# A change to a kernel

A Trainium2 kernel in Tile. Each change is traced through the code before it is run; then its result is given, and at the end why.

## The inputs

From the reference program:

~~~python
D_MODEL = 1024
BATCH = 1
SEQ = 512
DEPTH = 4
CHUNK = 64
N_MIXERS = 3
N_GLA = (DEPTH + 2) // 3
N_MLA = (DEPTH + 1) // 3
N_CONV = DEPTH // 3
ALPHA = (2 * DEPTH) ** 0.25
BETA = (8 * DEPTH) ** -0.25
LN_EPS = 1e-5
RMS_EPS = 1e-6
PLE_DIM = 256
D_FF = 4 * D_MODEL
MAX_OFFSET = 4096
GLA_HEADS = 4
GLA_DK = D_MODEL // 2 // GLA_HEADS
GLA_DV = D_MODEL // GLA_HEADS
GLA_GATE_RANK = 16
GLA_TAU = 16.0
GLA_HK = GLA_HEADS * GLA_DK
GLA_HV = GLA_HEADS * GLA_DV
GLA_SPLITS = [GLA_HK, 2 * GLA_HK, 2 * GLA_HK + GLA_HV, 2 * GLA_HK + GLA_HV + D_MODEL]
GLA_IN = 2 * GLA_HK + GLA_HV + D_MODEL + GLA_GATE_RANK
MLA_HEADS = 8
MLA_NOPE = 128
MLA_ROPE = 64
MLA_V = 128
MLA_Q_RANK = 256
MLA_KV_RANK = 256
MLA_IN = MLA_Q_RANK + MLA_KV_RANK + MLA_ROPE
ROPE_BASE = 10000.0
Q_BLOCK = 128
CONV_WIDTH = 3
kernel_name = 'hybrid_gla_mla_shortconv_deepnorm_trunk'
~~~

The reference program's inputs, by name, type and shape:

~~~text
x: float32 [1, 512, 1024]
p: float32 [4, 1, 512, 256]
positions: int32 [1, 512]
gla_w_in: float32 [2, 1024, 3088]
gla_w_gate_up: float32 [2, 16, 512]
gla_b_gate: float32 [2, 512]
gla_norm_g: float32 [2, 256]
gla_w_out: float32 [2, 1024, 1024]
mla_w_in: float32 [1, 1024, 576]
mla_q_norm: float32 [1, 256]
mla_kv_norm: float32 [1, 256]
mla_w_uq: float32 [1, 256, 1536]
mla_w_ukv: float32 [1, 256, 2048]
mla_w_out: float32 [1, 1024, 1024]
conv_w_in: float32 [1, 1024, 3072]
conv_w: float32 [1, 3, 1024]
conv_w_out: float32 [1, 1024, 1024]
ln_g: float32 [4, 2, 1024]
ln_b: float32 [4, 2, 1024]
mlp_w1: float32 [4, 1024, 4096]
mlp_w2: float32 [4, 4096, 1024]
ple_w_gate: float32 [4, 1024, 1024]
ple_w_proj: float32 [4, 256, 1024]
~~~

## The kernel

This version passes the check below.

~~~python
import math
from contextlib import ExitStack
import numpy as np
import concourse.bass as bass
import concourse.tile as tile
from concourse import mybir
from concourse._compat import with_exitstack
F32 = mybir.dt.float32
F32R = mybir.dt.float32r
I32 = mybir.dt.int32
AF = mybir.ActivationFunctionType
ALU = mybir.AluOpType
AX = mybir.AxisListType
ENG = mybir.EngineType
P = 128
T = 512
NT = T // P
D = 1024
KB = D // P
DEPTH = 4
ALPHA = (2 * DEPTH) ** 0.25
LN_EPS = 1e-5
RMS_EPS = 1e-6
GH = 4
TAU = 16.0
AHEAD = 1
LEVELS = (64, 32, 16, 8, 4, 2, 1)
MH = 8
NEG = -1.0e30
MAGIC = 12582912.0
PIECE = 512
def _pieces(x, bits, n):
    out = []
    for _ in range(n - 1):
        s = 2.0 ** (bits - 1 - math.floor(math.log2(abs(x))))
        c = math.floor(x * s) / s
        out.append(c)
        x -= c
    out.append(float(np.float32(x)))
    return out
@with_exitstack
def trunk(ctx: ExitStack, tc: tile.TileContext, I: dict, out: bass.AP, layers=range(DEPTH)):
    nc = tc.nc
    V, A, G, PE, SP = nc.vector, nc.scalar, nc.gpsimd, nc.tensor, nc.sync
    wraw = ctx.enter_context(tc.tile_pool(name="wraw", bufs=2))
    wspl = ctx.enter_context(tc.tile_pool(name="wspl", bufs=4))
    r8 = ctx.enter_context(tc.tile_pool(name="r8", bufs=10))
    xnp = ctx.enter_context(tc.tile_pool(name="xnp", bufs=4))
    t2 = ctx.enter_context(tc.tile_pool(name="t2", bufs=8))
    gbp = ctx.enter_context(tc.tile_pool(name="gbp", bufs=1))
    cp = ctx.enter_context(tc.tile_pool(name="cp", bufs=1))
    sm = ctx.enter_context(tc.tile_pool(name="sm", bufs=2))
    pp = ctx.enter_context(tc.tile_pool(name="pp", bufs=8, space=bass.MemoryType.PSUM))
    dp = ctx.enter_context(tc.tile_pool(name="dp", bufs=2, space=bass.MemoryType.DRAM))
    ctx.enter_context(tc.manual_schedule(engines={ENG.PE}))
    cnt = [0]
    def nm(s):
        cnt[0] += 1
        return f"{s}_{cnt[0]}"
    def ring(shape, dt=F32):
        return r8.tile(shape, dt, tag="r8", name=nm("r"))
    def tmp(dt=F32, shape=(P, T)):
        return t2.tile(list(shape), dt, tag="t2", name=nm("t"))
    def bank():
        return pp.tile([P, T], F32, tag="ps", name=nm("ps"))
    def small(n, tag, bufs=2):
        return sm.tile([P, n], F32, tag=tag, name=nm(tag), bufs=bufs)
    def f(ap):
        return ap.bitcast(F32)
    def split(h, l, src, pre=None):
        A.copy(h, src)
        return V.tensor_tensor(out=l, in0=src, in1=f(h), op=ALU.subtract)
    def wload(ap, n=2048):
        raw = wraw.tile([P, 2048], F32, tag="raw", name=nm("raw"))
        h = wspl.tile([P, 2048], F32R, tag="wh", name=nm("wh"))
        l = wspl.tile([P, 2048], F32R, tag="wl", name=nm("wl"))
        SP.dma_start(raw[:, :n], ap)
        for c in range(0, n, PIECE):
            split(h[:, c : c + PIECE], l[:, c : c + PIECE], raw[:, c : c + PIECE])
        return h, l
    def v3(pair, c):
        return tuple(t.rearrange("p (k c) -> p k c", c=c) for t in pair)
    def mm3(o, a, b, start, stop):
        (ah, al), (bh, bl) = a, b
        PE.matmul(o, ah, bh, start=start, stop=False)
        PE.matmul(o, ah, bl, start=False, stop=False)
        PE.matmul(o, al, bh, start=False, stop=stop)
    ident = cp.tile([P, P], F32, tag="ident", name="ident")
    masks = cp.tile([P, len(LEVELS) + 1, P], I32, tag="masks", name="masks")
    ones = cp.tile([P, P], F32R, tag="ones", name="ones")
    nhalf = cp.tile([P, 4], F32, tag="nhalf", name="nhalf")
    bgate = cp.tile([P, 2, 4], F32, tag="bgate", name="bgate")
    normg = cp.tile([P, 2, 2], F32, tag="normg", name="normg")
    convw = cp.tile([P, 3, KB], F32, tag="convw", name="convw")
    freq = cp.tile([P, 2], F32, tag="freq", name="freq")
    perm = cp.tile([P, P], F32R, tag="perm", name="perm")
    def load_constants():
        V.memset(nhalf, -0.5)
        V.memset(f(ones), 1.0)
        praw = tmp()[:, :P]
        for t, n in ((bgate, "gla_bg"), (ident, "c_ident"), (masks, "c_masks"), (normg, "gla_ng"), (convw, "conv_w"),
                     (freq, "c_freq"), (praw, "c_perm")):
            SP.dma_start(t, I[n])
        A.copy(perm, praw)
    pend = []
    def flush(n=None):
        k = len(pend) if n is None else min(n, len(pend))
        for _ in range(k):
            pend.pop(0)()
    def rstd_of(dst, src, n, scale, eps):
        V.tensor_scalar(out=dst, in0=src, scalar1=scale, scalar2=eps, op0=ALU.mult, op1=ALU.add)
        G.tensor_tensor(out=dst, in0=dst, in1=nhalf[:, :n], op=ALU.pow)
    def ln_half(z, st, hf):
        V.bn_stats(st[:, 6 * hf : 6 * hf + 6], z[:, hf * 512 : hf * 512 + 512])
    def ln_apply(z, st, gb):
        mv = small(2, "mv")
        V.bn_aggr(mv, st.rearrange("p (a b) -> p a b", b=6))
        rs = small(1, "rs")
        rstd_of(rs, mv[:, 1:2], 1, 1.0, LN_EPS)
        V.scalar_tensor_tensor(out=z, in0=z, scalar=mv[:, 0:1], in1=gb[:, 0, :], op0=ALU.subtract, op1=ALU.mult)
        V.scalar_tensor_tensor(out=z, in0=z, scalar=rs, in1=gb[:, 1, :], op0=ALU.mult, op1=ALU.add)
    def ln_tr(t, z, xh, xl):
        for c in range(2):
            ps = bank().rearrange("p (k q) -> p k q", q=P)
            for k in range(4):
                PE.transpose(ps[:, k, :], z[:, (c * 4 + k) * P : (c * 4 + k + 1) * P], ident)
            sl = slice(t * P, t * P + P)
            split(xh[c][:, :, sl], xl[c][:, :, sl], ps)
    def new_xT():
        xh = [ring([P, 4, T], F32R) for _ in range(2)]
        xl = [ring([P, 4, T], F32R) for _ in range(2)]
        return xh, xl
    def load_gb(i, j):
        gb = gbp.tile([P, 2, D], F32, tag="gb", name=nm("gb"))
        SP.dma_start(gb[:, 0, :], I["ln_g"][2 * i + j : 2 * i + j + 1, :].broadcast_to([P, D]))
        SP.dma_start(gb[:, 1, :], I["ln_b"][2 * i + j : 2 * i + j + 1, :].broadcast_to([P, D]))
        return gb
    def xk(x, k, sl=slice(None)):
        xh, xl = x
        return xh[k // 4][:, k % 4, sl], xl[k // 4][:, k % 4, sl]
    def stat_group(w, cb, x, nk=KB, sl=slice(None), o=None, hooks={}):
        ps = bank() if o is None else o
        for k in range(nk):
            if k in hooks:
                hooks[k]()
            c = slice(cb * P, cb * P + P)
            mm3(ps[:, sl], (w[0][:, k, c], w[1][:, k, c]), xk(x, k, sl), k == 0, k == nk - 1)
        return ps
    def nat_group(lhs, ws, t, hooks={}):
        ps = bank()
        n = len(ws) * 4
        for k in range(n):
            if k in hooks:
                hooks[k]()
            w = ws[k // 4]
            mm3(ps, lhs(k, t), (w[0][:, k % 4, :], w[1][:, k % 4, :]), k == 0, k == n - 1)
        return ps
    def add_norm(lhs, unit, xn, gb, scaled, pre=None):
        sts = [small(12, f"st{t}", 1) for t in range(NT)]
        new = []
        for hf in range(2):
            ws = [v3(wload(unit(hf, c)), 512) for c in range(2)]
            for t in range(NT):
                hk = pre(t) if hf == 0 and pre else {}
                if hf == 1 and t >= 2:
                    new = new or [new_xT()]
                    hk = {5: lambda t=t: ln_tr(t - 2, xn[t - 2], *new[0])}
                ps = nat_group(lhs, ws, t, hk)
                z = xn[t][:, hf * 512 : hf * 512 + 512]
                if scaled:
                    V.scalar_tensor_tensor(out=z, in0=z, scalar=ALPHA, in1=ps, op0=ALU.mult, op1=ALU.add)
                else:
                    V.tensor_tensor(out=z, in0=z, in1=ps, op=ALU.add)
                ln_half(xn[t], sts[t], hf)
                if hf == 1:
                    ln_apply(xn[t], sts[t], gb)
        return new[0]
    def out_proj(i, lhs, wname, j, xn, pre=None):
        return add_norm(lhs, lambda hf, c: I[wname][j, hf, c], xn, load_gb(i, 0), True, pre)
    def mlp(i, x, xn):
        def hidden_out(ps, hh, hl, fb):
            r = tmp()
            A.activation(r, ps, AF.Relu)
            A.activation(r, r, AF.Square)
            split(hh[:, fb, :], hl[:, fb, :], r)
        hid = {}
        def up(g):
            ws = [v3(wload(I["mlp_w1"][i, 2 * g + u]), 256) for u in range(2)]
            hh, hl = ring([P, 4, T], F32R), ring([P, 4, T], F32R)
            hid[g] = (hh, hl)
            if g > 0:
                for fb in range(4):
                    hidden_out(stat_group(ws[fb // 2], fb % 2, x), hh, hl, fb)
                return
            pss = [bank() for _ in range(4)]
            for half in range(2):
                for fb in range(4):
                    hk = {}
                    if half == 0 and fb in (1, 3):
                        hk = {2: lambda t=2 + fb // 2: ln_tr(t, xn[t], *x)}
                    stat_group(ws[fb // 2], fb % 2, x, sl=slice(half * 256, half * 256 + 256), o=pss[fb], hooks=hk)
                    if half == 1:
                        hidden_out(pss[fb], hh, hl, fb)
        def lhs_of(g):
            hs = [hid.pop(2 * g), hid.pop(2 * g + 1)]
            def lhs(k, t):
                s = slice(t * P, t * P + P)
                return tuple(h[:, k % 4, s] for h in hs[k // 4])
            return lhs
        def down(g):
            lhs = lhs_of(g)
            for hf in range(2):
                ws = [v3(wload(I["mlp_w2"][i, hf, 2 * g + c]), 512) for c in range(2)]
                for t in range(NT):
                    ps = nat_group(lhs, ws, t)
                    z = xn[t][:, hf * 512 : hf * 512 + 512]
                    if g == 0:
                        V.scalar_tensor_tensor(out=z, in0=z, scalar=ALPHA, in1=ps, op0=ALU.mult, op1=ALU.add)
                    else:
                        V.tensor_tensor(out=z, in0=z, in1=ps, op=ALU.add)
        up(0)
        up(1)
        for g in range(3):
            up(2 * g + 2)
            down(g)
            up(2 * g + 3)
        return add_norm(lhs_of(3), lambda hf, c: I["mlp_w2"][i, hf, 6 + c], xn, load_gb(i, 1), False)
    def ple(i, x, xn, last):
        pT = v3(wload(I["pT"][i], 1024), 512)
        wp = v3(wload(I["ple_proj"][i]), 1024)
        proj = [ring([P, 4, T]) for _ in range(2)]
        for db in range(KB):
            ps = bank()
            for k in range(2):
                c = slice(db * P, db * P + P)
                mm3(ps, (wp[0][:, k, c], wp[1][:, k, c]), (pT[0][:, k, :], pT[1][:, k, :]), k == 0, k == 1)
            A.copy(proj[db // 4][:, db % 4, :], ps)
            if db == 1:
                ln_tr(2, xn[2], *x)
            if db == 5:
                ln_tr(3, xn[3], *x)
        if not last:
            nh, nl = new_xT()
            xd = dp.tile([T, D], F32, tag="xd", name=nm("xd"))
        else:
            nh = nl = xd = None
        ins = None
        for db in range(KB):
            if db % 2 == 0:
                wg = v3(wload(I["ple_gate"][i, db // 2]), 256)
            xh, xl = xk(x, db)
            xs = tmp()
            V.tensor_tensor(out=xs, in0=f(xh), in1=f(xl), op=ALU.add)
            sg = tmp()
            if last and db == KB - 1:
                ps = bank()
                for q in range(2):
                    sl = slice(256 * q, 256 * q + 256)
                    stat_group(wg, db % 2, x, sl=sl, o=ps)
                for q in range(2):
                    sl = slice(256 * q, 256 * q + 256)
                    A.activation(sg[:, sl], ps[:, sl], AF.Sigmoid)
                    V.tensor_tensor(out=sg[:, sl], in0=sg[:, sl], in1=proj[db // 4][:, db % 4, sl], op=ALU.mult)
                    V.tensor_tensor(out=sg[:, sl], in0=sg[:, sl], in1=xs[:, sl], op=ALU.add)
                    SP.dma_start(out[db * P : db * P + P, sl], sg[:, sl])
                continue
            ps = stat_group(wg, db % 2, x)
            A.activation(sg, ps, AF.Sigmoid)
            V.tensor_tensor(out=sg, in0=sg, in1=proj[db // 4][:, db % 4, :], op=ALU.mult)
            V.tensor_tensor(out=sg, in0=sg, in1=xs, op=ALU.add)
            if last:
                SP.dma_start(out[db * P : db * P + P, :], sg)
                continue
            ins = split(nh[db // 4][:, db % 4, :], nl[db // 4][:, db % 4, :], sg)
            def back(sg=sg, db=db):
                ps = bank().rearrange("p (t q) -> p t q", q=P)
                for t in range(NT):
                    PE.transpose(ps[:, t, :], sg[:, t * P : t * P + P], ident)
                o = tmp()
                o3 = o.rearrange("p (t q) -> p t q", q=P)
                A.copy(o3, ps)
                SP.dma_start(xd.rearrange("(t p) d -> p t d", p=P)[:, :, db * P : db * P + P], o3)
            pend.append(back)
            if len(pend) > 2:
                flush(1)
        return (nh, nl), xd, ins
    def load_xn(xd, after):
        xn = []
        with tc.issue_after(after.ins):
            for t in range(NT):
                z = xnp.tile([P, D], F32, tag="xn", name=nm("xn"))
                A.dma_start(z, xd[t * P : t * P + P, :])
                xn.append(z)
        return xn
    def gla(i, j, x, xd, first=None):
        em, exps = [], []
        k4, q4, T4 = ring([P, GH, T]), ring([P, GH, T]), ring([P, GH, T])
        def load(name, u):
            return v3(wload(I[name][j, u]), 256)
        w = load("gla_k", 0) if first is None else v3(first[:2], 256)
        pss = [bank(), bank()]
        for k in range(KB):
            for h in range(2):
                c = slice(h * P, h * P + P)
                mm3(pss[h], (w[0][:, k, c], w[1][:, k, c]), xk(x, k), k == 0, k == KB - 1)
        for h in range(2):
            A.copy(k4[:, h, :], pss[h])
        if first is None:
            graw = wraw.tile([P, 2048], F32, tag="raw", name=nm("raw"))
            SP.dma_start(graw[:, :1536], I["gla_g"][j])
        else:
            graw = first[2]
        gs = wspl.tile([P, 2048], F32R, tag="wh", name=nm("wh"))
        ul = wspl.tile([P, 2048], F32R, tag="wl", name=nm("wl"))
        r32, s32 = (w[:, :1024].rearrange("p (n c) -> p n c", c=32) for w in (graw, gs))
        A.copy(s32[:, :, 0:16], r32[:, :, 0:16])
        V.tensor_tensor(out=s32[:, :, 16:32], in0=r32[:, :, 16:32], in1=f(s32[:, :, 0:16]), op=ALU.subtract)
        uc = slice(1024, 1536)
        A.copy(gs[0:64, uc], graw[0:64, uc])
        A.copy(ul[64:128, uc], graw[64:128, uc])
        V.tensor_tensor(out=gs[64:128, uc], in0=graw[64:128, uc], in1=f(ul[64:128, uc]), op=ALU.subtract)
        ps = bank()
        g8 = gs[:, :1024].rearrange("p (k c) -> p k c", c=P)
        for k in range(KB):
            xh, xl = xk(x, k)
            PE.matmul(ps, g8[:, k, :], xh, start=k == 0, stop=False)
            PE.matmul(ps, g8[:, k, :], xl, start=False, stop=k == KB - 1)
        gm = tmp(F32R)
        A.copy(gm, ps)
        for r0 in (32, 96):
            rows = slice(r0, r0 + 32)
            V.tensor_tensor(out=gm[rows], in0=ps[rows], in1=f(gm[rows]), op=ALU.subtract)
        flush()
        def gate_logs():
            for hh in range(GH):
                z = bank()
                c = slice(1024 + hh * P, 1024 + hh * P + P)
                PE.matmul(z, gs[:, c], gm, start=True, stop=True)
                b = bgate[:, j, hh : hh + 1]
                e = tmp()
                A.activation(e, z, AF.Abs, bias=b)
                m = tmp()
                V.tensor_scalar(out=m, in0=z, scalar1=b, scalar2=0.0, op0=ALU.add, op1=ALU.min)
                last = A.activation(e, e, AF.Exp, scale=-1.0)
                em.append((e, m))
            with tc.issue_after(last.ins):
                for hh, (e, m) in enumerate(em):
                    last = A.activation(e, e, AF.Ln, bias=1.0)
                    V.tensor_tensor(out=m, in0=m, in1=e, op=ALU.subtract)
                    for t in range(NT):
                        s = slice(t * P, t * P + P)
                        V.tensor_tensor_scan(T4[:, hh, s], f(ones), m[:, s], 0.0, ALU.mult, ALU.add)
            exps.append(last)
        w = load("gla_k", 1)
        if first is not None:
            load_constants()
        for cb in range(2):
            A.copy(k4[:, 2 + cb, :], stat_group(w, cb, x))
            if cb == 0:
                gate_logs()
        Pd = ring([P, GH, NT, P])
        St = [ring([P, 2, 3, 256]) for _ in range(2)]
        def act_exp(o, a):
            with tc.issue_after(exps[0].ins):
                exps.append(A.activation(o, a, AF.Exp, scale=1.0 / TAU))
        def tt(ap, t):
            return ap[:, t * P : t * P + P]
        def bank3():
            return bank().rearrange("p (t q) -> p t q", q=P)
        def single(h, mi, factors):
            e = []
            def prep():
                hl = tmp(F32R), tmp(F32R)
                split(*hl, factors())
                e.extend(hl)
            def mm():
                ps = bank()
                for n, m in enumerate(e):
                    PE.matmul(ps, ones, m, start=n == 0, stop=n == 1)
                keep(h, mi, ps.rearrange("p (t q) -> p t q", q=P))
            return prep, mm
        def keep(h, mi, ps):
            V.copy_predicated(Pd[:, h], masks[:, mi, :].unsqueeze(1).broadcast_to([P, NT, P]), ps)
        def own(h):
            def factors():
                y = tmp()
                V.tensor_tensor(out=y, in0=q4[:, h, :], in1=k4[:, h, :], op=ALU.mult)
                return y
            return single(h, len(LEVELS), factors)
        def neighbour(h):
            def factors():
                e = tmp()[:, : T // 2]
                y = tmp()
                t2v, k2v, y2v = (a.rearrange("p (n c) -> p n c", c=2) for a in (T4[:, h, :], k4[:, h, :], y))
                G.tensor_tensor(out=e, in0=t2v[:, :, 1], in1=t2v[:, :, 0], op=ALU.subtract)
                act_exp(e, e)
                for c in range(2):
                    V.tensor_tensor(out=y2v[:, :, c], in0=k2v[:, :, 1 - c], in1=e, op=ALU.mult)
                V.tensor_tensor(out=y, in0=y, in1=q4[:, h, :], op=ALU.mult)
                return y
            return single(h, len(LEVELS) - 1, factors)
        def level(h, li):
            e = []
            def prep():
                b = LEVELS[li]
                nb = T // (2 * b)
                d = tmp()
                tv = T4[:, h, :].rearrange("p (n c b) -> p n c b", c=2, b=b)
                dv = d.rearrange("p (n c b) -> p n c b", c=2, b=b)
                ref = tv[:, :, 0, b - 1 : b].broadcast_to([P, nb, b])
                G.tensor_tensor(out=dv[:, :, 0, :], in0=ref, in1=tv[:, :, 0, :], op=ALU.subtract)
                G.tensor_tensor(out=dv[:, :, 1, :], in0=tv[:, :, 1, :], in1=ref, op=ALU.subtract)
                act_exp(d, d)
                kE = tmp()
                V.tensor_tensor(out=kE, in0=k4[:, h, :], in1=d, op=ALU.mult)
                qE = tmp()
                (G if li % 2 else V).tensor_tensor(out=qE, in0=q4[:, h, :], in1=d, op=ALU.mult)
                e.extend((kE, qE))
            def mm():
                ps = bank3()
                for t in range(NT):
                    PE.matmul(ps[:, t, :], tt(e[0], t), tt(e[1], t), start=True, stop=True)
                if li:
                    keep(h, li, ps)
                else:
                    A.copy(Pd[:, h], ps)
                    G.memset(Pd[64:128, h, :, 0:64], 0.0)
            return prep, mm
        def inter(h):
            e = {}
            def prep():
                e["g"] = small(3, "gend")
                t3 = T4[:, h, :].rearrange("p (t q) -> p t q", q=P)[:, 0:3, :]
                act_exp(e["g"], t3[:, :, P - 1])
                d = e["d"] = tmp()[:, : 3 * P]
                G.tensor_tensor(out=d.rearrange("p (t q) -> p t q", q=P),
                                in0=t3[:, :, P - 1 : P].broadcast_to([P, 3, P]), in1=t3, op=ALU.subtract)
                act_exp(d, d)
                V.tensor_tensor(out=d, in0=k4[:, h, : 3 * P], in1=d, op=ALU.mult)
            def turn():
                ps = bank()
                for t in range(3):
                    PE.transpose(tt(ps, t), tt(e["d"], t), ident)
                kI = e["k"] = tmp()[:, : 3 * P]
                A.copy(kI, ps[:, : 3 * P])
            def mm():
                st = St[h // 2][:, h % 2]
                for n in range(2):
                    ps = bank()
                    os = [(t, ps[:, t % 2 * 256 : t % 2 * 256 + 256]) for t in range(2 * n, min(2 * n + 2, 3))]
                    for t, o in os:
                        PE.matmul(o, tt(e["k"], t), v[t][:, h * 256 : h * 256 + 256], start=True, stop=True)
                    for t, o in os:
                        if t == 0:
                            A.copy(st[:, 0, :], o)
                        else:
                            V.scalar_tensor_tensor(out=st[:, t, :], in0=st[:, t - 1, :], scalar=e["g"][:, t : t + 1],
                                                   in1=o, op0=ALU.mult, op1=ALU.add)
            return [(prep, turn), (lambda: None, mm)]
        def q_in(h):
            def prep():
                eT = tmp()
                act_exp(eT, T4[:, h, :])
                V.tensor_tensor(out=q4[:, h, :], in0=q4[:, h, :], in1=eT, op=ALU.mult)
            return (lambda: None), prep
        items = []
        for h in range(GH):
            mine = [level(h, li) for li in range(len(LEVELS) - 1)] + [neighbour(h), own(h)]
            more = [(inter(h - 1), (2, 5))] if 0 < h < 3 else [(inter(2), (1, 3)), (inter(3), (4, 6))] if h == 3 else []
            for n, m in enumerate(mine):
                items.append(m)
                items += [it[at.index(n)] for it, at in more if n in at]
            items.append(q_in(h))
        prepped, done, groups = [0], [0], [0]
        def step(last=False):
            groups[0] += 1
            while done[0] < len(items) and (last or done[0] * 17 < groups[0] * len(items)):
                while prepped[0] < min(done[0] + 1 + AHEAD, len(items)):
                    items[prepped[0]][0]()
                    prepped[0] += 1
                items[done[0]][1]()
                done[0] += 1
        for u in range(2):
            w = load("gla_q", u)
            for cb in range(2):
                h = 2 * u + cb
                A.mul(q4[:, h, :], stat_group(w, cb, x), 128.0 ** -0.5)
                if h >= 2:
                    step()
        v = [xnp.tile([P, D], F32, tag="xn", name=nm("v")) for _ in range(NT)]
        for hf in range(2):
            ws = [v3(wload(I["gla_v"][j, hf, c]), 512) for c in range(2)]
            for t in range(NT):
                ps = nat_group(lambda k, t: xk(x, k, slice(t * P, t * P + P)), ws, t)
                vi = A.copy(v[t][:, hf * 512 : hf * 512 + 512], ps)
                step()
        r = [ring([P, 4, T]) for _ in range(2)]
        for u in range(4):
            w = load("gla_r", u)
            for cb in range(2):
                b = 2 * u + cb
                A.copy(r[b // 4][:, b % 4, :], stat_group(w, cb, x))
                step()
        step(True)
        for b in range(KB):
            rb = r[b // 4][:, b % 4, :]
            with tc.issue_after(exps[-1].ins):
                A.activation(rb, rb, AF.Silu)
            V.tensor_scalar(out=rb, in0=rb, scalar1=normg[:, j, b % 2 : b % 2 + 1], scalar2=None, op0=ALU.mult)
        if xd is None:
            xd = I["x"]
        xn = load_xn(xd, vi)
        oT = [None] * NT
        osc = {}
        def pv(t):
            ss = small(4, "ss")
            pss = []
            osc[t] = [tmp(), tmp()]
            for hp in range(2):
                ps = bank()
                pss.append(ps)
                for hh in range(2):
                    h = 2 * hp + hh
                    o = ps[:, hh * 256 : hh * 256 + 256]
                    if t:
                        PE.matmul(o, q4[:, h, t * P : t * P + P], St[hp][:, hh, t - 1, :], start=True, stop=False)
                    PE.matmul(o, Pd[:, h, t, :], v[t][:, h * 256 : h * 256 + 256], start=t == 0, stop=True)
                for hh in range(2):
                    h = 2 * hp + hh
                    o = ps[:, hh * 256 : hh * 256 + 256]
                    c = slice(hh * 256, hh * 256 + 256)
                    A.activation(osc[t][hp][:, c], o, AF.Square, accum_out=ss[:, h : h + 1])
            rs = small(4, "rs4")
            rstd_of(rs, ss, 4, 1.0 / 256, RMS_EPS)
            for hp in range(2):
                o = osc[t][hp]
                for hh in range(2):
                    h = 2 * hp + hh
                    c = slice(hh * 256, hh * 256 + 256)
                    V.tensor_scalar(out=o[:, c], in0=pss[hp][:, c], scalar1=rs[:, h : h + 1], scalar2=None, op0=ALU.mult)
        def gate(t):
            oT[t] = ring([P, 2, KB, P], F32R)
            for c in range(2):
                ps = bank().rearrange("p (k q) -> p k q", q=P)
                for k in range(4):
                    PE.transpose(ps[:, k, :], osc[t][c][:, k * P : k * P + P], ident)
                y = tmp()
                y3 = y.rearrange("p (k q) -> p k q", q=P)
                V.tensor_tensor(out=y3, in0=ps, in1=r[c][:, :, t * P : t * P + P], op=ALU.mult)
                split(oT[t][:, 0, c * 4 : c * 4 + 4, :], oT[t][:, 1, c * 4 : c * 4 + 4, :], y3)
        def pre(t):
            if t == 0:
                pv(0)
                pv(1)
                pv(2)
                gate(0)
                pv(3)
                gate(1)
                return {4: lambda: gate(2)}
            return {4: lambda: gate(3)} if t == 1 else {}
        return out_proj(i, lambda k, t: (oT[t][:, 0, k, :], oT[t][:, 1, k, :]), "gla_out", j, xn, pre), xn
    def mla(i, x, xd, dep):
        gq = gbp.tile([P, 2, D], F32, tag="gb", name=nm("gq"))
        gain = gq[:, 0, 0:512]
        SP.dma_start(gq[:, 0, 0:512], I["mla_gain"][0:1, :].broadcast_to([P, 512]))
        posi = gq[:, 0, 512:1024].bitcast(I32)
        SP.dma_start(posi, I["pos"].broadcast_to([P, T]))
        misc = ring([P, 2, T])
        COS, SIN = misc[:, 0, :], misc[:, 1, :]
        ws = [v3(wload(I["mla_c"][c]), 512) for c in range(2)]
        cn = []
        cT = (ring([P, 4, T], F32R), ring([P, 4, T], F32R))
        def c_tr(t):
            ps = bank().rearrange("p (k q) -> p k q", q=P)
            for k in range(4):
                PE.transpose(ps[:, k, :], cn[t][:, k * P : k * P + P], ident)
            sl = slice(t * P, t * P + P)
            split(cT[0][:, :, sl], cT[1][:, :, sl], ps)
        for t in range(NT):
            hk = {6: lambda t=t: c_tr(t - 1)} if t else {5: flush}
            ps = nat_group(lambda k, t: xk(x, k, slice(t * P, t * P + P)), ws, t, hk)
            ss = small(2, "ss2")
            o = tmp()
            for c in range(2):
                cc = slice(c * 256, c * 256 + 256)
                sq = A.activation(o[:, cc], ps[:, cc], AF.Square, accum_out=ss[:, c : c + 1])
            rs = small(2, "rs2")
            rstd_of(rs, ss, 2, 1.0 / 256, RMS_EPS)
            for c in range(2):
                cc = slice(c * 256, c * 256 + 256)
                V.scalar_tensor_tensor(out=o[:, cc], in0=ps[:, cc], scalar=rs[:, c : c + 1], in1=gain[:, cc],
                                       op0=ALU.mult, op1=ALU.mult)
            cn.append(o)
        wk = v3(wload(I["mla_kr"], 1024), 128)
        ps_kr = stat_group(wk, 0, x, hooks={6: lambda: c_tr(3)})
        with tc.issue_after(dep.ins):
            V.tensor_copy(SIN, posi)
            V.tensor_scalar(out=SIN, in0=SIN, scalar1=freq[:, 0:1], scalar2=None, op0=ALU.mult)
            V.tensor_scalar(out=COS, in0=SIN, scalar1=1.0 / (2 * math.pi), scalar2=MAGIC, op0=ALU.mult, op1=ALU.add)
            V.tensor_scalar(out=COS, in0=COS, scalar1=MAGIC, scalar2=None, op0=ALU.subtract)
            for c in _pieces(2 * math.pi, 8, 4):
                V.scalar_tensor_tensor(out=SIN, in0=COS, scalar=-c, in1=SIN, op0=ALU.mult, op1=ALU.add)
            tp = float(np.float32(2 * math.pi))
            pi = float(np.nextafter(np.float32(math.pi), np.float32(0)))
            V.tensor_scalar(out=COS, in0=SIN, scalar1=pi, scalar2=-tp, op0=ALU.is_gt, op1=ALU.mult)
            V.tensor_tensor(out=SIN, in0=SIN, in1=COS, op=ALU.add)
            V.tensor_scalar(out=COS, in0=SIN, scalar1=-pi, scalar2=tp, op0=ALU.is_lt, op1=ALU.mult)
            V.tensor_tensor(out=SIN, in0=SIN, in1=COS, op=ALU.add)
            V.tensor_scalar(out=SIN, in0=SIN, scalar1=pi, scalar2=-pi, op0=ALU.min, op1=ALU.max)
            V.scalar_tensor_tensor(out=COS, in0=SIN, scalar=-1.0, in1=SIN, op0=ALU.mult, op1=ALU.max)
            V.tensor_scalar(out=COS, in0=COS, scalar1=-1.0, scalar2=math.pi / 2, op0=ALU.mult, op1=ALU.add)
            with tc.issue_after(sq.ins):
                A.activation(COS, COS, AF.Sin)
                A.activation(SIN, SIN, AF.Sin)
            V.tensor_scalar(out=SIN, in0=SIN, scalar1=freq[:, 1:2], scalar2=None, op0=ALU.mult)
        def rope(put, ps, scale):
            h, l, y = tmp(F32R), tmp(F32R), tmp()
            A.mul(h, ps, scale)
            V.scalar_tensor_tensor(out=l, in0=ps, scalar=scale, in1=f(h), op0=ALU.mult, op1=ALU.subtract)
            V.scalar_tensor_tensor(out=y, in0=ps, scalar=scale, in1=COS, op0=ALU.mult, op1=ALU.mult)
            def fin():
                sw = bank()
                PE.matmul(sw, perm, h, start=True, stop=False)
                PE.matmul(sw, perm, l, start=False, stop=True)
                z = tmp()
                V.tensor_tensor(out=z, in0=sw, in1=SIN, op=ALU.mult)
                V.tensor_tensor(out=y, in0=y, in1=z, op=ALU.add)
                put(y)
            pend.append(fin)
        kr = ring([P, 2, T], F32R)
        rope(lambda y: split(kr[:, 0, :], kr[:, 1, :], y), ps_kr, 1.0)
        def lat_group(w, cb, b0):
            ps = bank()
            for k in range(2):
                c = slice(cb * P, cb * P + P)
                mm3(ps, (w[0][:, k, c], w[1][:, k, c]), (cT[0][:, b0 + k, :], cT[1][:, b0 + k, :]), k == 0, k == 1)
            return ps
        wv = v3(wload(I["mla_uv"]), 1024)
        v = [xnp.tile([P, D], F32, tag="xn", name=nm("v")) for _ in range(NT)]
        def values(t):
            for hf in range(2):
                ps = bank()
                for k in range(2):
                    c = slice(hf * 512, hf * 512 + 512)
                    s = slice(t * P, t * P + P)
                    mm3(ps, (cT[0][:, 2 + k, s], cT[1][:, 2 + k, s]), (wv[0][:, k, c], wv[1][:, k, c]), k == 0, k == 1)
                dst = v[t][:, hf * 512 : hf * 512 + 512]
                vi = A.copy(dst, ps)
            return vi
        for t in range(NT - 1):
            values(t)
            if t == 1:
                flush()
        qs = 192.0 ** -0.5
        qr = ring([P, 4, T], F32R), ring([P, 4, T], F32R)
        wr = v3(wload(I["mla_uqr"], 1024), 512)
        top, low = slice(0, 64), slice(64, 128)
        def q_rope(b):
            even, odd = (qr[b // 2][:, 2 * (b % 2) + e, :] for e in range(2))
            def put(y):
                x = tmp(F32R)
                A.copy(even[top], y[top])
                A.copy(x[low], y[low])
                V.tensor_tensor(out=x[top], in0=y[top], in1=f(even[top]), op=ALU.subtract)
                V.tensor_tensor(out=odd[low], in0=y[low], in1=f(x[low]), op=ALU.subtract)
                G.dma_start(even[low], x[top])
                G.dma_start(odd[top], x[low])
            rope(put, lat_group(wr, b, 0), qs)
        q_rope(0)
        wq = v3(wload(I["mla_uqn"]), 1024)
        wk = v3(wload(I["mla_uk"]), 1024)
        prob, probT, obank, heads = {}, {}, {}, {}
        def head(h):
            qk = heads[h] = ring([P, 4, T], F32R)
            ps = lat_group(wq, h, 0)
            A.mul(qk[:, 0, :], ps, qs)
            V.scalar_tensor_tensor(out=qk[:, 1, :], in0=ps, scalar=qs, in1=f(qk[:, 0, :]), op0=ALU.mult, op1=ALU.subtract)
            split(qk[:, 2, :], qk[:, 3, :], lat_group(wk, h, 2))
        def score(h, t):
            ps = bank()
            n = (t + 1) * P
            sl = slice(t * P, t * P + P)
            qk = heads[h]
            mm3(ps[:, :n], (qk[:, 0, sl], qk[:, 1, sl]), (qk[:, 2, :n], qk[:, 3, :n]), True, False)
            for p in range(2):
                PE.matmul(ps[:, :n], qr[h // 4][:, h % 4, sl], kr[:, p, :n], start=False, stop=p == 1)
            V.memset(ps[0:64, n - 64 : n], NEG)
            mx = small(1, "mx", 4)
            V.tensor_reduce(out=mx, in_=ps[:, :n], axis=AX.X, op=ALU.max, negate=True)
            e = tmp()
            sme = small(1, "sme", 4)
            A.activation(e[:, :n], ps[:, :n], AF.Exp, bias=mx, accum_out=sme)
            V.reciprocal(sme, sme)
            V.tensor_scalar(out=e[:, :n], in0=e[:, :n], scalar1=sme, scalar2=None, op0=ALU.mult)
            prob[h, t] = e
        items = [(h, t) for h in range(MH) for t in range(NT)]
        head(0)
        flush()
        head(1)
        for n in range(3):
            score(*items[n])
        vi = values(NT - 1)
        head(2)
        xn = load_xn(xd, vi)
        oT = {}
        def ptr(h, t):
            e = prob.pop((h, t))
            ps = bank()
            for s in range(t + 1):
                PE.transpose(ps[:, s * P : s * P + P], e[:, s * P : s * P + P], ident)
            pt = tmp()
            n = (t + 1) * P
            if t % 2:
                A.copy(pt[:, :n], ps[:, :n])
            else:
                V.tensor_copy(pt[:, :n], ps[:, :n])
            probT[h, t] = pt
        def pvm(h, t):
            if t == 0:
                obank[h] = bank()
            o = obank[h]
            pt = probT.pop((h, t))
            for s in range(t + 1):
                PE.matmul(o[:, t * P : t * P + P], v[s][:, h * P : h * P + P], pt[:, s * P : s * P + P],
                          start=s == 0, stop=s == t)
            if t == NT - 1:
                if h % 2 == 0:
                    oT[h // 2] = ring([P, 4, T], F32R)
                split(oT[h // 2][:, h % 2, :], oT[h // 2][:, 2 + h % 2, :], obank.pop(h))
        def advance(n):
            if n < len(items):
                score(*items[n])
                if n % NT == 3 and 2 < n // NT + 2 < MH:
                    head(n // NT + 2)
                if n % 8 == 4 and n // 8 < 3:
                    q_rope(n // 8 + 1)
                if n % 8 == 6:
                    flush()
            if 0 <= n - 3 < len(items):
                ptr(*items[n - 3])
            if 0 <= n - 5 < len(items):
                pvm(*items[n - 5])
        for n in range(3, len(items) + 2):
            advance(n)
        def pre(t):
            return {n + 1: lambda n=n: advance(len(items) + 2 + n) for n in range(3)} if t == 0 else {}
        def lhs(k, t):
            s = slice(t * P, t * P + P)
            return oT[k // 2][:, k % 2, s], oT[k // 2][:, 2 + k % 2, s]
        return out_proj(i, lhs, "mla_out", 0, xn, pre), xn
    def conv(i, x, xd):
        oT = []
        xn = None
        for u in range(4):
            wc = [v3(wload(I["conv_in"][s, u]), 256) for s in range(1)]
            if u % 2 == 0:
                oT.append((ring([P, 4, T], F32R), ring([P, 4, T], F32R)))
            ct, zt = [], []
            for cb in range(2):
                ps = stat_group(wc[0], cb, x)
                c = tmp()
                ci = A.copy(c, ps)
                ct.append(c)
                flush()
            wu = v3(wload(I["conv_in"][1, u]), 256)
            for cb in range(2):
                b = 2 * u + cb
                ps = stat_group(wu, cb, x)
                y = ct[cb]
                V.tensor_tensor(out=y, in0=y, in1=ps, op=ALU.mult)
                z = tmp()
                V.tensor_scalar(out=z, in0=y, scalar1=convw[:, 2, b : b + 1], scalar2=None, op0=ALU.mult)
                for d in (1, 2):
                    V.scalar_tensor_tensor(out=z[:, d:], in0=y[:, : T - d], scalar=convw[:, 2 - d, b : b + 1],
                                           in1=z[:, d:], op0=ALU.mult, op1=ALU.add)
                zt.append(z)
            wb = v3(wload(I["conv_in"][2, u]), 256)
            for cb in range(2):
                b = 2 * u + cb
                ps = stat_group(wb, cb, x)
                z = zt[cb]
                V.tensor_tensor(out=z, in0=z, in1=ps, op=ALU.mult)
                split(oT[b // 4][0][:, b % 4, :], oT[b // 4][1][:, b % 4, :], z)
            if u == 2:
                xn = load_xn(xd, ci)
        def lhs(k, t):
            s = slice(t * P, t * P + P)
            return oT[k // 4][0][:, k % 4, s], oT[k // 4][1][:, k % 4, s]
        return out_proj(i, lhs, "conv_out", 0, xn), xn
    x = new_xT()
    first = wraw.tile([P, 2048], F32, tag="raw", name="raw_first")
    fh = wspl.tile([P, 2048], F32R, tag="wh", name="wh_first")
    fl = wspl.tile([P, 2048], F32R, tag="wl", name="wl_first")
    raws = [tmp() for _ in range(KB)]
    for k0, k1 in ((0, 1), (1, 2), (2, 4), (4, 6), (6, 8)):
        c = slice(256 * k0, 256 * k1)
        SP.dma_start(first[:, c], I["gla_k"][0, 0][:, c])
        split(fh[:, c], fl[:, c], first[:, c])
        for k in range(k0, k1):
            SP.dma_start(raws[k], I["xT"][k // 4][:, k % 4 * T : k % 4 * T + T])
        for k in range(k0, k1):
            split(x[0][k // 4][:, k % 4, :], x[1][k // 4][:, k % 4, :], raws[k])
    graw = wraw.tile([P, 2048], F32, tag="raw", name="raw_gate")
    SP.dma_start(graw[:, :1536], I["gla_g"][0])
    xd, dep = None, None
    layers = list(layers)
    for i in layers:
        if i % 3 == 0:
            xln, xn = gla(i, i // 3, x, xd if xd is not None else I["x"], (fh, fl, graw) if i == 0 else None)
        elif i % 3 == 1:
            xln, xn = mla(i, x, xd if xd is not None else I["x"], dep)
        else:
            xln, xn = conv(i, x, xd if xd is not None else I["x"])
        x2 = mlp(i, xln, xn)
        x, xd, dep = ple(i, x2, xn, i == layers[-1])
def _stat(w, cols=256):
    w = np.asarray(w)
    k, n = w.shape
    return w.reshape(k // P, P, n // cols, cols).transpose(2, 1, 0, 3).reshape(n // cols, P, -1)
def _mov(w):
    w = np.asarray(w)
    k, n = w.shape
    return w.reshape(k // 512, 4, P, n // 512, 512).transpose(3, 0, 2, 1, 4).reshape(n // 512, k // 512, P, 2048)
def _kblk(w):
    w = np.asarray(w)
    k, n = w.shape
    return w.reshape(k // P, P, n).transpose(1, 0, 2).reshape(P, -1)
def _layout(a):
    a = {k: np.asarray(v) for k, v in a.items()}
    o = {}
    x = a["x"][0]
    o["x"] = x
    o["xT"] = x.T.reshape(2, 4, P, T).transpose(0, 2, 1, 3).reshape(2, P, 2048)
    o["pT"] = np.stack([_kblk(p[0].T) for p in a["p"]])
    o["pos"] = a["positions"]
    gi = a["gla_w_in"]
    o["gla_q"] = np.stack([_stat(w[:, 0:512]) for w in gi])
    o["gla_k"] = np.stack([_stat(w[:, 512:1024]) for w in gi])
    o["gla_v"] = np.stack([_mov(w[:, 1024:2048]) for w in gi])
    o["gla_r"] = np.stack([_stat(w[:, 2048:3072]) for w in gi])
    g = []
    for w, up in zip(gi, a["gla_w_gate_up"]):
        g.append(np.concatenate([_kblk(np.tile(w[:, 3072:3088], (1, 8))), np.tile(up, (8, 1))], axis=1))
    o["gla_g"] = np.stack(g)
    o["gla_bg"] = a["gla_b_gate"].reshape(2, 4, P).transpose(2, 0, 1)
    o["gla_ng"] = a["gla_norm_g"].reshape(2, 2, P).transpose(2, 0, 1)
    o["gla_out"] = np.stack([_mov(w) for w in a["gla_w_out"]])
    mi = a["mla_w_in"][0]
    o["mla_c"] = _mov(mi[:, 0:512])[0]
    o["mla_kr"] = _kblk(np.tile(mi[:, 512:576], (1, 2)))
    o["mla_gain"] = np.concatenate([a["mla_q_norm"], a["mla_kv_norm"]], axis=1)
    uq = a["mla_w_uq"][0].reshape(256, MH, 192)
    o["mla_uqn"] = _kblk(uq[:, :, :128].reshape(256, 1024))
    o["mla_uqr"] = _kblk(uq[:, :, 128:].reshape(256, 512))
    ukv = a["mla_w_ukv"][0].reshape(256, MH, 256)
    o["mla_uk"] = _kblk(ukv[:, :, :128].reshape(256, 1024))
    o["mla_uv"] = _kblk(ukv[:, :, 128:].reshape(256, 1024))
    o["mla_out"] = np.stack([_mov(w) for w in a["mla_w_out"]])
    ci = a["conv_w_in"][0]
    o["conv_in"] = np.stack([_stat(ci[:, 1024:2048]), _stat(ci[:, 2048:3072]), _stat(ci[:, 0:1024])])
    o["conv_w"] = a["conv_w"][0].reshape(3, KB, P).transpose(2, 0, 1)
    o["conv_out"] = np.stack([_mov(w) for w in a["conv_w_out"]])
    o["ln_g"] = a["ln_g"].reshape(8, D)
    o["ln_b"] = a["ln_b"].reshape(8, D)
    o["mlp_w1"] = np.stack([_stat(w) for w in a["mlp_w1"]])
    o["mlp_w2"] = np.stack([_mov(w) for w in a["mlp_w2"]])
    o["ple_gate"] = np.stack([_stat(w) for w in a["ple_w_gate"]])
    o["ple_proj"] = np.stack([_kblk(w) for w in a["ple_w_proj"]])
    o.update(_consts())
    return {k: np.ascontiguousarray(v) for k, v in o.items()}
def _consts():
    o = {"c_ident": np.eye(P, dtype=np.float32)}
    s, t = np.meshgrid(np.arange(P), np.arange(P), indexing="ij")
    m = np.zeros((P, len(LEVELS) + 1, P), np.int32)
    m[:, -1, :] = s == t
    for n, b in enumerate(LEVELS):
        pair = (s // (2 * b) == t // (2 * b)) & (s // b != t // b)
        m[:, n, :] = pair & (s < t) if b == 64 else pair
    o["c_masks"] = m
    j = np.arange(P)
    inv = (10000.0 ** (-np.arange(32) * 2.0 / 64)).astype(np.float32)
    o["c_freq"] = np.stack([inv[j % 32], np.where(j % 64 < 32, -1.0, 1.0)], axis=1).astype(np.float32)
    pm = np.zeros((P, P), np.float32)
    pm[j ^ 32, j] = 1.0
    o["c_perm"] = pm
    return o
def build(nc, arrays, layers=range(DEPTH)):
    I = {}
    for name, a in arrays.items():
        I[name] = nc.dram_tensor(f"in_{name}", a.shape, mybir.dt.from_np(a.dtype), kind="ExternalInput").ap()
    out = nc.dram_tensor("out_0_dram", (D, T), F32, kind="ExternalOutput").ap()
    with tile.TileContext(nc) as tc:
        trunk(tc, I, out, layers)
def kernel(**inputs):
    import concourse.bacc as bacc
    from concourse.bass_utils import run_bass_kernel_spmd
    nc = bacc.Bacc("TRN2", target_bir_lowering=False, num_devices=1)
    arrays = _layout(inputs)
    build(nc, arrays)
    r = run_bass_kernel_spmd(nc, [{f"in_{k}": v for k, v in arrays.items()}], core_ids=[0])
    return np.ascontiguousarray(r.results[0]["out_0_dram"].T).reshape(1, T, D)
~~~

## The check

Each version is built for the chip and then run in the instruction-level simulator with its race detector on. The run must end, and the outputs must be finite and agree with the reference within bounds. A version can fail by a data race, a semaphore race, a deadlock, NaN or inf, wrong values, a read of memory that it has not written, or a refusal by the build. The simulator fills memory that was never written with NaN and refuses most reads of bytes that still belong to an earlier tile. Tile gives a tile its slot at its first write; tiles of one tag take their slots in the order in which the code first writes them, while other ready work may be reordered; a deadlock over slots is found when the kernel is built.

## Change 1, to the kernel above

~~~diff
--- before.py
+++ after.py
@@ -23,7 +23,7 @@
 RMS_EPS = 1e-6
 GH = 4
 TAU = 16.0
-AHEAD = 1
+AHEAD = 2
 LEVELS = (64, 32, 16, 8, 4, 2, 1)
 MH = 8
 NEG = -1.0e30
@@ -164,7 +164,7 @@
                 hk = pre(t) if hf == 0 and pre else {}
                 if hf == 1 and t >= 2:
                     new = new or [new_xT()]
-                    hk = {5: lambda t=t: ln_tr(t - 2, xn[t - 2], *new[0])}
+                    hk = {4: lambda t=t: ln_tr(t - 2, xn[t - 2], *new[0])}
                 ps = nat_group(lhs, ws, t, hk)
                 z = xn[t][:, hf * 512 : hf * 512 + 512]
                 if scaled:
@@ -465,7 +465,7 @@
             return (lambda: None), prep
         items = []
         for h in range(GH):
-            mine = [level(h, li) for li in range(len(LEVELS) - 1)] + [neighbour(h), own(h)]
+            mine = [level(h, 0), own(h), level(h, 1), neighbour(h)] + [level(h, li) for li in range(2, len(LEVELS) - 1)]
             more = [(inter(h - 1), (2, 5))] if 0 < h < 3 else [(inter(2), (1, 3)), (inter(3), (4, 6))] if h == 3 else []
             for n, m in enumerate(mine):
                 items.append(m)
@@ -474,7 +474,7 @@
         prepped, done, groups = [0], [0], [0]
         def step(last=False):
             groups[0] += 1
-            while done[0] < len(items) and (last or done[0] * 17 < groups[0] * len(items)):
+            while done[0] < len(items) and (last or done[0] * 18 < groups[0] * len(items)):
                 while prepped[0] < min(done[0] + 1 + AHEAD, len(items)):
                     items[prepped[0]][0]()
                     prepped[0] += 1
@@ -647,10 +647,6 @@
                 dst = v[t][:, hf * 512 : hf * 512 + 512]
                 vi = A.copy(dst, ps)
             return vi
-        for t in range(NT - 1):
-            values(t)
-            if t == 1:
-                flush()
         qs = 192.0 ** -0.5
         qr = ring([P, 4, T], F32R), ring([P, 4, T], F32R)
         wr = v3(wload(I["mla_uqr"], 1024), 512)
@@ -666,7 +662,12 @@
                 G.dma_start(even[low], x[top])
                 G.dma_start(odd[top], x[low])
             rope(put, lat_group(wr, b, 0), qs)
+        values(0)
+        values(1)
+        flush()
         q_rope(0)
+        values(2)
+        flush()
         wq = v3(wload(I["mla_uqn"]), 1024)
         wk = v3(wload(I["mla_uk"]), 1024)
         prob, probT, obank, heads = {}, {}, {}, {}
@@ -694,12 +695,13 @@
             V.tensor_scalar(out=e[:, :n], in0=e[:, :n], scalar1=sme, scalar2=None, op0=ALU.mult)
             prob[h, t] = e
         items = [(h, t) for h in range(MH) for t in range(NT)]
+        vi = values(NT - 1)
+        q_rope(1)
         head(0)
         flush()
         head(1)
         for n in range(3):
             score(*items[n])
-        vi = values(NT - 1)
         head(2)
         xn = load_xn(xd, vi)
         oT = {}
@@ -732,9 +734,9 @@
                 score(*items[n])
                 if n % NT == 3 and 2 < n // NT + 2 < MH:
                     head(n // NT + 2)
-                if n % 8 == 4 and n // 8 < 3:
+                if n in (8, 16):
                     q_rope(n // 8 + 1)
-                if n % 8 == 6:
+                if n in (10, 18):
                     flush()
             if 0 <= n - 3 < len(items):
                 ptr(*items[n - 3])
~~~

### Trace

**Step 1. Hunks in order.**
1. `AHEAD = 2`: GLA items prepared further ahead; tag `t2` (8 slots).
2. `add_norm` hook 5 to 4: the place of `ln_tr` in the PE stream; two banks, `r8` writes.
3. `mine` reordered: `own` and `neighbour` move forward; `Pd`, masks, `t2`.
4. 17 becomes 18: which group runs which item; `v`, `St`, `r`, banks.
5. and 6. MLA `values(0..2)` move after `wr`, with `q_rope(0)` between; `wh`/`wl`, `xnp`, `pend`.
7. `values(3)` and `q_rope(1)` move before `head(0)`; `vi` is earlier.
8. `q_rope(2)`, `q_rope(3)` at n = 8, 16, flushed at 10, 18.

**Step 2. Item list.** Each head has 8 items plus `q_in`, and four `inter` pairs add 8: 44 items. Head 0 is 0..8. Head 1 is 9..19, with turn(0) at 12 and mm(0) at 16. Head 2 is 20..30, with turn(1) at 23 and mm(1) at 27. Head 3 is 31..43: turn(2) 33, mm(2) 36, turn(3) 38, mm(3) 41, `q_in` 43. The step calls number 2 + 8 + 8 = 18, then `step(True)`. At group 1, done reaches 3 and prepped 5. At group 18, 43·18 = 774 < 792, so all are done; nothing is lost.

**Step 3. Are `q4`, `k4` and `v` written before the moved preps?** Group 1 comes after head 2 of q, group 2 after head 3; early items need head 0 only. mm(0) needs `v` half 0: 16·18 = 288 < 44g gives g = 7, and groups 3..6 close half 0. mm(2) needs half 1: 648 < 44g gives g = 15, in the r groups. Could AHEAD read a `q4` that `q_in` has already scaled? `q_in` returns `(lambda: None), prep`, so the scaling is in the second slot, after every item of its head was prepared. Another head's prep reads another slice.

**Step 4. Order of writes to `Pd`.** `level(h, 0)` does `A.copy(Pd[:, h], ps)` over everything and then the memset, so it must be first. It is `mine[0]`. `own` writes under the diagonal mask, and the finer levels under `pair`; s // b != t // b with equal s // 2b makes the masks disjoint, so their order has no effect. `own` indexes `len(LEVELS)` and `neighbour` `len(LEVELS) - 1`, unchanged.

**Step 5. Do eight `t2` slots suffice?** A level prep writes d, kE, qE and keeps two. Without kI: 2 + 2 + 3 = 7. At item 13 kI(0) is live from turn 12 to mm 16: 13 (neighbour) holds h,l, 14 holds 2, kI 1, and the prep of 15 takes 3: 8 exactly. At 14 the ahead item is 16, with an empty prep. Item 24 is the same: 24, 25, kI, then 3 for 26 gives 8. Head 3: at 35, kI + 2 + 3 for item 37 is 6; at 40, kI + 2 + 3 for 42 is 6. The neighbour prep at item 11: 2 + 1 + e,y, then e dies and h,l come, at most 7 even if e lingers. At `q_in` 8: items 9, 10 hold 4 and eT is 1. `gm`, `em` precede and their last readers do not depend on later `t2` tiles. No ninth is demanded.

**Step 6. `r8` and banks in the r groups.** Live at b = 0: x 4, k4, q4, T4, Pd, St0, r0 = 10. With 17, mm(2) ran at group 14 (612 < 616), before r1's first write; now it runs at 15, after it. So r1 is eleventh and St1 twelfth. Is that a cycle? x is released by PE after group b = 7, provided PE gets banks. Groups: 15 does 35, 36; 16 does 37..39; 17 does 40, 41. Banks held for waiting copies: b4, then mm(2) 2 = 3; b5 = 4 plus a transient; b6 = 5, item 40 transient, mm(3) 2 = 7; b7 = 8. Item 42 waits: 756 > 748, so it is after b7. The b7 matmuls then complete, x frees four slots, r1 and St1 get theirs. Counted with only x's slots coming free, it fits without spare. `gend` has two buffers, for inter(2) and inter(3).

**Step 7. Hook 4.** `ln_tr(t - 2, ...)` reads `xn[t-2]`, whose `ln_apply` is traced two trips earlier. The k = 4 hook exists since n = 8. The open group is in its own bank; two live tiles never share one, so the transposes cannot clear its bits.

**Step 8. MLA weights and values.** `wh` order: ws0, ws1, kr, wv, wr, wq, wk. wr replaces ws0, wq ws1, wk kr, all last read before `values`. Four remain live: wv, wr, wq, wk; wv ends at `values(3)`. `qs`, `qr`, `q_rope` are all defined above the moved calls. `v` takes the four `xnp` slots, and `load_xn` follows in code, its tiles waiting for v's release as its first writes come after. `vi` is still bound before `load_xn`, only earlier on ACT.

**Step 9. `pend`.** The kr rope is flushed after `values(1)`, so `kr` exists before any score. `q_rope(0)` is flushed after `values(2)`, `q_rope(1)` by the flush after `head(0)`; both fill `qr[0]` before `score(0, 0)`. `q_rope(2)` at 8, flush 10, is needed at item 16. `q_rope(3)` at 16, flush 18, is needed at 24. Nothing remains after 18.

**Step 10. `t2` while a rope is pending.** At n = 8 after the score: e5..e8, pt3, pt4 = 6, and h, l, y make 9. Does it stall for ever? The lat matmuls need only a bank; then PE does transpose of item 5, freeing e5 for y, and `pvm(3)`, freeing pt3 for pt5. At n = 9, e9 takes e6's slot, pt6 takes pt4's. At n = 10, e10 and z take h's and l's slots after the perm matmuls, x takes z's. PE never waits on the blocked writes. Starts n = 8, 16 have `obank` just ending, and no `head` falls in 8..10 or 16..18.

**Step 11. `r8` in attention.** At flush 10: misc, cT 2, kr, qr 2, heads 2 and 3, oT0 = 9. `head(4)` at 11 makes 10; at 15 `head(5)` follows the last score of head 3. oT1 at 16: at most 10, qr0 now being released. `head(6)` at 19 follows head 4's last read. No cycle.

**Step 12. Weighing.** No wrong read or value was found. The riskiest new thing is the tight slot use: the `t2` count of 8 at items 13 and 24, closed by the empty prep `(lambda: None, mm)` of the following inter item, and, on the count of step 6, the 8 banks at b = 7, closed by item 42 falling in group 18. The forecast is a pass, deadlock being the leftover risk.

Verdict before the run: it passes the check (chance of passing: 85 in 100).

### Result

The version passed the check.

## Why change 1 passed

A near version read memory that it had not written, or went out of bounds:

~~~text
RuntimeError: Attempt to read data for sbuf tensor r_703_5219 (id: 510) accessed memory that's potentially conflicting with
  - r_568_4357 (line 62, id: 419)
~~~

From that version to this one:

~~~diff
--- before.py
+++ after.py
@@ -25,5 +25,4 @@
 TAU = 16.0
 AHEAD = 2
-Q0, Q1 = 0, 2
 LEVELS = (64, 32, 16, 8, 4, 2, 1)
 MH = 8
@@ -698,5 +697,7 @@
         items = [(h, t) for h in range(MH) for t in range(NT)]
         vi = values(NT - 1)
+        q_rope(1)
         head(0)
+        flush()
         head(1)
         for n in range(3):
@@ -734,7 +735,7 @@
                 if n % NT == 3 and 2 < n // NT + 2 < MH:
                     head(n // NT + 2)
-                if n % 8 == Q0 and n // 8 < 3:
+                if n in (8, 16):
                     q_rope(n // 8 + 1)
-                if n % 8 == Q1:
+                if n in (10, 18):
                     flush()
             if 0 <= n - 3 < len(items):
~~~

The weak place is `q_rope(1)`. It writes `qr[0][:, 2, :]` and `qr[0][:, 3, :]`, which `score` reads for heads 2 and 3, first at item 8.

The near version called `q_rope` in `advance` under `n % 8 == Q0 and n // 8 < 3`, with Q0 = 0. The driving loop is `for n in range(3, len(items) + 2)`, so n = 0 never comes. Only n = 8 and 16 match, giving `q_rope(2)` and `q_rope(3)`. Block 1 was never produced. Its bytes in the `r8` slot still belonged to an earlier ring tile when item 8 read them. That fits the message: a read of `r_703_5219` conflicting with `r_568_4357`. It names only `r` tiles, so `r_703` being `qr[0]` is likely, not shown.

This version calls `q_rope(1)` before `head(0)`, and the `flush()` after `head(0)` runs its `fin` and `put`, before `score(*items[0])`. Without that flush, `fin` would wait for n = 10, after item 8 (not run). `if n in (8, 16)` and the flushes at 10 and 18 serve blocks 2 and 3, first read at items 16 and 24.

The rule comes from the message and the simulator's stated check: for most reads, bytes must be written under the tile's own name before they are read.

On a chip. No chip run of this version is shown, and a pass in the simulator leaves that open.

The trace in hindsight. The forecast was right. Step 9 decided it: it places all four rope blocks and their flushes ahead of items 0, 8, 16 and 24, though it does not mention that `advance` starts at 3.

Step 10 is false in "PE never waits on the blocked writes". `pvm` of item 5 at n = 10 reads pt5, whose write waited for a slot, and the transposes of e9 come at n = 12. What holds is that each of these two slots is freed by PE work placed earlier: `pvm(3)` for pt5, the transposes of item 6 for e9.

The counts of 44 items, 8 `t2` slots, 8 banks and 9 to 10 `r8` tiles recount correctly. The pass settles the doubt about deadlock over those slots and banks, in the build and simulator.

To carry over. When calls made inside a pipelined loop are moved to other trip numbers, list each block's call, its flush and its first reader against the loop's real start, since a condition that matches only a skipped trip leaves that block unwritten.
